# A change to a kernel

A Trainium2 kernel in raw Bass. Each change is traced through the code before it is run; then its result is given, and at the end why.

## The inputs

From the reference program:

~~~python
D_MODEL = 1024
BATCH = 1
SEQ = 256
DEPTH = 1
HEAD_DIM = 64
ROT_DIM = HEAD_DIM // 4
ROPE_THETA = 500000.0
NORM_EPS = 1e-6
NEG_INF = -1e30
BIG = 1e30
A_HEADS = 8
A_BLOCK = 256
A_TOPK = 3
A_QBLOCK = 64
B_HEADS = 8
B_KV_HEADS = 2
B_GROUP = B_HEADS // B_KV_HEADS
CMP_LEN = 32
CMP_STRIDE = 16
CMP_HIDDEN = 256
SLC_BLOCK = 64
SLC_TOPN = 16
WINDOW = 512
B_QBLOCK = 64
PEER_HEADS = 8
PEER_NKEYS = 128
PEER_N = PEER_NKEYS * PEER_NKEYS
PEER_QDIM = 256
PEER_HALF = PEER_QDIM // 2
PEER_TOPK = 16
PEER_CHUNK = 128
A_WIDTH = A_HEADS * HEAD_DIM
B_WIDTH = B_HEADS * HEAD_DIM
B_KV_WIDTH = B_KV_HEADS * HEAD_DIM
N_BRANCH = 2
IN_COLS = 3 * A_WIDTH + B_WIDTH + 6 * B_KV_WIDTH + 3 * B_HEADS + N_BRANCH * D_MODEL
DEPTH_2 = 2
CHUNK = 64
MEM_LEN = 256
SGU_BLOCK = 128
A_GROUPS = 4
A_WIDTH_2 = D_MODEL // 2
A_GROUP_DIM = A_WIDTH_2 // A_GROUPS
POOL_WINDOWS = (2, 4, 8, 16)
B_WIDTH_2 = D_MODEL // 2
B_GROUP_DIM = B_WIDTH_2 // len(POOL_WINDOWS)
C_WIDTH = D_MODEL
CONV_K = 3
def setup_inputs(seed=0):
    out = dict(first_inputs(seed))
    for name, value in second_inputs(seed + 1).items():
        if name != "x":
            out[name + "_2"] = value
    return out
def setup_inputs(seed=0):
    import zlib
    import numpy as np
    out = dict(_drawn_inputs(seed))
    spreads = {}
    factors = {'b_merge': 3.157,
     'a_q_g': 4.745,
     'a_k_g': 4.021,
     'b_q_g': 4.045,
     'b_kc_g': 6.275,
     'b_ks_g': 5.648,
     'b_kw_g': 5.597,
     'cmp_pos_k': 4.902,
     'cmp_k_b1': 8.0,
     'cmp_k_b2': 8.0,
     'cmp_v_b1': 5.91,
     'cmp_v_b2': 3.634,
     'sgu_ln_g_2': 7.22,
     'sgu_ln_b_2': 25.642,
     'sgu_b_2': 3.167,
     'ffn_conv_b_2': 8.0,
     'pool_scale_2': 3.466}
    for name, (base, spread) in spreads.items():
        noise = np.random.default_rng([zlib.crc32(name.encode()), seed]).standard_normal(out[name].shape)
        drawn = base * np.exp(spread * noise) if base else spread * noise
        out[name] = __import__('jax').numpy.asarray(drawn.astype(out[name].dtype))
    for name, factor in factors.items():
        out[name] = (out[name] * factor).astype(out[name].dtype)
    return out
~~~

## The kernel

This version passes the check below. Parts that the changes do not touch are left out, as marked.

~~~python
from contextlib import ExitStack
import numpy as np
import concourse.bass as bass
from concourse import mybir
F32 = mybir.dt.float32
F16 = mybir.dt.float16
U32 = mybir.dt.uint32
ALU = mybir.AluOpType
ACT = mybir.ActivationFunctionType
AXX = mybir.AxisListType.X
P = 128
D = 1024
KT = D // P
T = 256
TT = T // P
# ... lines 16 to 19 left out
SLOT = 2048
# ... lines 21 to 40 left out
PAIRS_HALF = 64
# ... lines 42 to 62 left out
FT_SEVEN = FT - FT_TILED
def up_bank(j):
    return 4 + 2 * (j % 2) if j < FT_TILED + 2 else 2 * (j % 2)
def turn_banks(n, i):
    if n < 2:
        return ((0, 1), (2, 3))[i] if n == 0 else ((4, 5), (0, 1))[i]
    return (0, 1) if i == 0 else (4, 5)
def conv_bank(n):
# ... lines 71 to 78 stand in the diff
            ("c_in", 12), ("c_out", 4),
            ("q1", 4), ("o1", 4), ("ffn1", 33)]
START, SLOTS = {}, 0
for _name, _n in SECTIONS:
    START[_name] = SLOTS
    SLOTS += _n
SMALL = {}
_at = 0
# ... lines 87 to 104 left out
STREAM_PART = 64
# ... lines 106 to 108 left out
        self.eng, self.sem, self.n, self.more = eng, sem, 0, 0
# ... lines 110 to 116 left out
def build(nc, streams, small_d, first_d, second_d, mem_d, x_d, u_rows, v_rows, held_d, kv_scratch, out_d):
    ctx = ExitStack()
    with ctx:
        def sb(name, shape, dt=F32):
            return ctx.enter_context(nc.sbuf_tensor(name, shape, dt))
        def sem(name):
            return ctx.enter_context(nc.semaphore(name))
        ring = sb("ring", [P, RING, SLOT])
        xres = sb("xres", [P, TT, D])
# ... lines 126 to 142 left out
        ps = ctx.enter_context(nc.psum_tensor("ps", [P, 8, 512], F32))
# ... lines 144 to 160 left out
        yT = a1.take(8 * T).rearrange("p (j t) -> p j t", j=8)
        mT = a1.take(8 * T).rearrange("p (j t) -> p j t", j=8)
# ... lines 163 to 186 left out
        memT = mem_raw.rearrange("p (k t) -> p k t", k=KT)
        p_sums = [prob_and_PT[:, 0:4096].rearrange("p (s k n) -> p s k n", s=4, k=4),
                  gT.rearrange("p j t -> p (j t)").rearrange("p (s k n) -> p s k n", s=4, k=4)]
        px_sums = yT.rearrange("p j t -> p (j t)").rearrange("p (s k n) -> p s k n", s=4, k=4)
# ... lines 191 to 195 left out
        kv_stage = a_kv.take(2 * KT * T)
        v0_stage = kv_stage[:, KT * T:].rearrange("p (i n) -> p i n", i=TT)
        k1_stage = yT
        v1_stage = mT.rearrange("p k t -> p (k t)").rearrange("p (i n) -> p i n", i=TT)
# ... lines 200 to 243 left out
        HELD_FREE = START["peer_v"] + HALF_BLOCKS // 2 + -(-(held_at + 2 * SLOT - HALF_BLOCKS * DENSE) // (2 * DENSE))
# ... lines 245 to 282 left out
        slot_done = sem("slot_done")
        x_in, small_in, first_in = [sem(f"x_in_{i}") for i in range(TT)], sem("small_in"), sem("first_in")
# ... lines 285 to 288 left out
        xn_ready, xt_psum = sem("xn_ready"), sem("xt_psum")
# ... lines 290 to 322 left out
        arena_free = sem("arena_free")
        moments_ready, ln_rstd = sem("moments_ready"), sem("ln_rstd")
        tile_psum, q_psum = sem("tile_psum"), sem("q_psum")
        xPT_by_dve, xo_by_dve = sem("xPT_by_dve"), sem("xo_by_dve")
        uv_ready, sgu_psum, ya_ready, yaT_psum = sem("uv_ready"), sem("sgu_psum"), sem("ya_ready"), sem("yaT_psum")
        y2_by_act, y2_by_dve = sem("y2_by_act"), sem("y2_by_dve")
        xb_copied, pooled_ready, pool_psum = sem("xb_copied"), sem("pooled_ready"), sem("pool_psum")
# ... lines 330 to 335 stand in the diff
        xo_psum, xo_ready = sem("xo_psum"), sem("xo_ready")
        ffn_g_copied, ffn_conv_ready, ffn_gelu, ffn_hid = (
            sem("ffn_g_copied"), sem("ffn_conv_ready"), sem("ffn_gelu"), sem("ffn_hid"))
        pads_zero = sem("pads_zero")
        x_sums_ready, w_sums_ready = sem("x_sums_ready"), sem("w_sums_ready")
        first_copied, seven_added = sem("first_copied"), sem("seven_added")
        h_sums_ready, down_w_ready = sem("h_sums_ready"), sem("down_w_ready")
        first_out_ready = sem("first_out_ready")
        c_h_copied, c_ready = sem("c_h_copied"), sem("c_ready")
        units = [("moba", p, i) for p in range(PAIRS) for i in range(TT)] + \
                [("nsa", p, i) for p in range(PAIRS) for i in range(TT)]
        NU = len(units)
        TILES = (1, 0)
        block = ctx.enter_context(nc.Block())
        @block.sync
        def _(sp):
# ... lines 352 to 357 stand in the diff
                first_slot = part * STREAM_PART
                begin = RING if part == 0 else 0
                with sp.Fori(begin // RING, stream.shape[0] // RING) as n:
                    for r in range(RING):
                        sp.wait_ge(slot_done, n * RING + (first_slot - RING + r + 1))
                        sp.dma_start(ring[:, r, :], stream[n * RING + r]).then_inc(loaded[r], 16)
                for r in range(stream.shape[0] % RING):
                    n = stream.shape[0] // RING * RING + r
                    sp.wait_ge(slot_done, first_slot + n - RING + 1)
                    sp.dma_start(ring[:, r, :], stream[n]).then_inc(loaded[r], 16)
            for i in range(TT):
                for hf in range(2):
                    sp.wait_ge(x_ready, 12 + 2 * i + hf + 1)
                    c = slice(512 * hf, 512 * (hf + 1))
                    sp.dma_start(out_d[i * P:(i + 1) * P, c], xres[:, i, c]).then_inc(out_stored, 16)
            sp.wait_ge(out_stored, 64)
        @block.tensor
        def _(pe):
            pos = [0]
            def slot(section=None, k=0, more=0):
                n = pos[0]
                if section is not None:
                    assert n == START[section] + k, (section, k, n)
                pos[0] += 1
                pe.wait_ge(loaded[n % RING], 16 * (n // RING + 1) + more)
                return ring[:, n % RING, :]
            def feature_major(w, bank, act, tiles=(0, 1)):
                for t in tiles:
                    for k in range(KT):
                        ins = pe.matmul(ps[:, bank, t * T:(t + 1) * T],
                                        w[:, k * 2 * P + t * P:k * 2 * P + (t + 1) * P],
                                        act[:, k, :], start=(k == 0), stop=(k == KT - 1))
                return ins
            def token_major(w, bank0, act, k0, kn, first_k, last_k):
                for i in range(TT):
                    for k in range(kn):
                        ins = pe.matmul(ps[:, bank0 + i, :], act[:, k0 + k, i * P:(i + 1) * P],
# ... lines 395 to 397 left out
            def turn_tile(n, i):
                if n < 2:
                    pe.wait_ge(xn_ready, 2 * n + i + 1)
                else:
                    pe.wait_ge(x_ready, 2 * (n - 2) + i + 1)
                source = xn if n < 2 else xres
                for hf, bank in enumerate(turn_banks(n, i)):
                    for k in range(4):
                        c = (4 * hf + k) * P
                        ins = pe.transpose(ps[:, bank, k * P:(k + 1) * P], source[:, i, c:c + P], ident)
                    ins.then_inc(xt_psum, 1)
            def tiles_out(weights, act_of, n, start=range(8), ready=None, bank0=4):
                held = []
                for i in range(TT):
                    for s in range(4):
# ... lines 413 to 416 left out
                        elif s == 3 and n is not None:
                            turn_tile(n, 0)
# ... lines 419 to 444 left out
            def tiles_in(n, weights, banks, between=None, after=None):
                held = []
                for i in range(TT):
# ... lines 448 to 452 left out
                    for s, bank in enumerate(banks):
                        if i == 0:
# ... lines 455 to 457 left out
                            if s == 3:
                                turn_tile(n, 1)
# ... lines 460 to 467 left out
                            ins.then_inc(q_psum, 1)
                        if i == 1 and after and s:
                            after(s - 1)
                    if i == 0 and between:
                        between()
            pe.wait_ge(first_half_in, 16)
            pe.wait_ge(mem_half_in, 16)
# ... lines 475 to 492 stand in the diff
                b0, sums = 4 * (1 - c % 2), p_sums[c % 2]
                x11, x12, x22 = xT[:, 0:4, 0:P], xT[:, 4:8, 0:P], xT[:, 4:8, P:T]
                x1, x2, x3, x4 = (px_sums[:, n] for n in range(4))
                def product(b, half, x, weight):
                    for k in range(4):
                        ins = pe.matmul(ps[:, b0 + b, half * T:(half + 1) * T], x[:, k, :], weight[:, k, :],
                                        start=(k == 0), stop=(k == 3))
                    return ins
                if c < 2:
                    pe.wait_ge(xkv_ready, 1)
                else:
                    pe.wait_ge(proj_added, c - 1)
                w1 = slot("proj", 2 * c).rearrange("p (k n) -> p k n", k=4)
                product(0, 0, x11, w1[:, :, 0:T])
# ... lines 507 to 520 stand in the diff
            pe.wait_ge(first_in, 16)
            for i in range(TT):
                for k in range(KT):
                    ins = pe.matmul(ps[:, 0, 24 * i:24 * (i + 1)], xT[:, k, i * P:(i + 1) * P],
                                    w_bgate[:, k, :], start=(k == 0), stop=(k == KT - 1))
            ins.then_inc(bgate_psum, 1)
            feature_major(slot("bc"), 1, xT).then_inc(slot_done, 1)
            for s in range(4):
# ... lines 529 to 532 left out
                w = slot("mgate_a", s)
                feature_major(w, 3 if s % 2 == 0 else 0, xT).then_inc(slot_done, 1)
# ... lines 535 to 546 left out
            for kv in range(2):
                if kv == 1:
                    pe.wait_ge(qkT_ready, 7)
                for q in range(2):
                    w = slot("cmp", 2 * kv + q)
# ... lines 552 to 566 left out
            def scores(u):
# ... lines 568 to 573 left out
                for r in range(2):
                    rows = slice(HEAD * r, HEAD * (r + 1))
# ... lines 576 to 601 left out
            def values(u):
# ... lines 603 to 606 left out
                c = slice(0, P)
# ... lines 608 to 627 left out
            def fill(n):
                if n < 8:
                    s, t = n // 2, n % 2
                    if t == 0:
                        if s:
                            pe.wait_ge(mgate_ready, 4 + s)
                        fill_slots["gate"] = slot("mgate_b", s)
                    w = fill_slots["gate"]
                    for k in range(KT):
                        ins = pe.matmul(ps[:, 6, t * T:(t + 1) * T], w[:, k * 2 * P + t * P:k * 2 * P + (t + 1) * P],
                                        xT[:, k, :], start=(k == 0), stop=(k == KT - 1))
                    if t == 1:
                        ins.then_inc(slot_done, 1)
                    return
                half, i, kh = (n - 8) // 4, n // 2 % 2, n % 2
# ... lines 643 to 649 stand in the diff
                    ins = pe.matmul(ps[:, 6, :], memT[:, 4 * kh + k, i * P:(i + 1) * P],
                                    fill_slots[kh][:, k * 512:(k + 1) * 512],
                                    start=(kh == 0 and k == 0), stop=(kh == 1 and k == 3))
                if i == 1:
                    ins.then_inc(slot_done, 1)
                elif kh == 1:
                    ins.then_inc(v_psum, 1)
# ... lines 657 to 675 left out
            for s in range(4):
                w = slot("merge", s)
                q, b = s // 2, s % 2
                for j in range(4):
                    for k in range(4):
                        ins = pe.matmul(ps[:, 4 * q + j, b * T:(b + 1) * T],
                                        w[:, k * 512 + j * P:k * 512 + (j + 1) * P],
                                        yT[:, 4 * b + k, :], start=(k == 0), stop=(k == 3))
# ... lines 684 to 687 left out
            tiles_out(lambda s: slot("w_out", s), lambda k, i: mT[:, k, i * P:(i + 1) * P], 1, ready=merged, bank0=0)
# ... lines 689 to 699 left out
            tiles_in(1, lambda s: slot("peer_q", s), QUERY_BANKS[0:4], after=key_scores)
# ... lines 701 to 712 left out
            for h in range(4, PH):
                pe.wait_ge(pq_ready, h - 3 if h < 6 else h - 1)
                w = slot("peer_q", h)
                feature_major(w, QUERY_BANKS[h], xT).then_inc(slot_done, 1)
                key_scores(h - 1)
            pe.wait_ge(x_sparse_ready, 1)
            pe.wait_ge(x_ready, 2)
            for q in range(4):
                for k in (2 * q, 2 * q + 1):
                    for i in range(TT):
                        c = (k % 2) * T + i * P
                        ins = pe.transpose(ps[:, q, c:c + P], xres[:, i, k * P:(k + 1) * P], ident)
                ins.then_inc(xres_T_psum, 1)
# ... lines 726 to 737 stand in the diff
                                            v1_slots[kh][:, k * 512:(k + 1) * 512],
                                            start=(kh == 0 and k == 0), stop=(kh == 1 and k == 3))
                        if i == 1:
# ... lines 741 to 746 stand in the diff
                pe.wait_ge(loaded[place % RING], 16 * (place // RING + 1) + turns * 16)
                return ring[:, place % RING, :]
            def up_block(w, o, n, first=False):
                if not first:
                    pe.wait_ge(expert_gelu, n - 1)
                for k in range(KT):
                    ins = pe.matmul(ps[:, o % 2, 0:DENSE], w[:, (o % 2) * D + k * P:(o % 2) * D + (k + 1) * P],
# ... lines 754 to 763 left out
            def gates(q, b, hf, first=False):
# ... lines 765 to 767 left out
                for t in range(GROUP):
                    for part in range(2):
                        ins = pe.matmul(ps[:, 2 + b, t * HEAD:(t + 1) * HEAD], e2[:, b, t, :],
                                        e1[:, b, part, t, :], start=(part == 0), stop=(part == 1))
# ... lines 772 to 805 left out
            pe.wait_ge(xkv_ready, 16)
# ... lines 807 to 822 left out
            def ab_pool(i):
                for s in range(2):
                    if i == 0:
                        ab_slots["pool", s] = slot("ab_pool", s)
# ... lines 827 to 836 left out
            def ab_v(i):
                for kh in range(2):
                    if i == 0:
                        ab_slots["v", kh] = slot("ab_v", kh)
# ... lines 841 to 857 left out
            for k in range(KT):
                for part, (name, n) in enumerate((("fold", SPARSE_A), ("fold_b", SPARSE_B))):
                    c = (k % 2) * T + (T - SPARSE_A, DENSE)[part]
                    ins = pe.matmul(ps[:, 4 + k // 2, c:c + n], sparse_sum[:, part, k * P:(k + 1) * P], sm(name),
# ... lines 862 to 896 left out
            tiles_out(lambda s: slot("ab_out", s), y2_tile, 3,
                      ready=lambda i, s: pe.wait_ge(y2_by_dve, i + 1))
            def cross(layer):
# ... lines 900 to 929 left out
                tiles_in(3 + 3 * layer, lambda s: slot(f"q{layer}", s), range(4), between=first_scores)
# ... lines 931 to 942 left out
                tiles_out(lambda s: slot(f"o{layer}", s), y2_tile, 4 + 3 * layer, ready=step_out)
            def feed_forward(layer):
                d0 = FT * layer
                name = f"ffn{layer}"
                def up(j):
                    q = FT_SEVEN * layer + j - FT_TILED
                    w = slot(name, j).rearrange("p (k t n) -> p k t n", k=KT, t=2)
# ... lines 950 to 971 left out
                def down(m):
                    w = slot(name, FT + m).rearrange("p (b n) -> p b n", b=4)
# ... lines 974 to 992 left out
                tiles_in(4 + 3 * layer, lambda s: slot(name, s), range(4))
# ... lines 994 to 998 left out
                def tail(s):
                    pe.wait_ge(ffn_hid, d0 + first_tail + 2 * s + 2)
                    return slot(name, FT + FT_PAIRS + s)
# ... lines 1002 to 1005 left out
            tiles_in(5, lambda s: slot("c_in", s), [conv_bank(n) for n in range(4)])
            for n in range(4, 12):
# ... lines 1008 to 1010 left out
                w = slot("c_in", n)
                feature_major(w, conv_bank(n), xT).then_inc(slot_done, 1)
            def convolved(i, s):
                if i == 0:
                    pe.wait_ge(c_ready, 2 * s + 2)
            tiles_out(lambda s: slot("c_out", s), y2_tile, 6, ready=convolved)
            cross(1)
            feed_forward(1)
        @block.scalar
        def _(act):
# ... lines 1021 to 1029 stand in the diff
                    if n == 0:
                        act.wait_ge(x_in[i], 16)
                    else:
# ... lines 1033 to 1049 stand in the diff
            act.wait_ge(bgate_psum, 1)
            act.activation(gb.rearrange("p i n -> p (i n)"), ps[:, 0, 0:48], ACT.Sigmoid).then_inc(gb_ready, 1)
            def merge_gate(n, done, bank):
                act.wait_ge(slot_done, done)
                for t in range(2):
                    a = SMALL["b_merge"][0] + 2 * n + t
                    ins = act.activation(gT[:, 2 * n + t, :], ps[:, bank, t * T:(t + 1) * T],
                                         ACT.Sigmoid, bias=small[:, a:a + 1])
                ins.then_inc(mgate_ready, 1)
            for s in range(4):
                merge_gate(s, START["mgate_a"] + s + 1, 3 if s % 2 == 0 else 0)
            for u in range(7):
                act.wait_ge(qkT_psum, u + 1)
                act.copy(qkT[:, 2 * u:2 * u + 2, :].rearrange("p j t -> p (j t)"), ps[:, 4 + u % 4, :])\
                    .then_inc(qkT_ready, 1)
            for kv in range(2):
                act.wait_ge(slot_done, START["cmp"] + 2 * kv + 2)
# ... lines 1067 to 1085 left out
            def unit_turned(u):
# ... lines 1087 to 1092 left out
                if kind == "nsa":
                    act.copy(pt[:, 8 * P:9 * P], ps[:, 2 * (u % 2), 0:P]).then_inc(probc_copied, 1)
                for a in range(0, k, 4):
                    w = min(4, k - a) * P
                    ins = act.copy(pt[:, a * P:a * P + w], ps[:, 4 + a // 4, 0:w])
                ins.then_inc(probT_ready, 1)
            def fill_copy(n):
                if n % 2 == 0:
                    return
                if n < 8:
                    merge_gate(4 + n // 2, START["mgate_b"] + n // 2 + 1, 6)
                    return
                half, i = (n - 8) // 4, n // 2 % 2
                if i == 0:
                    act.wait_ge(v_psum, half + 1)
                else:
                    act.wait_ge(slot_done, START["v0"] + 2 * half + 2)
                act.copy(v0_stage[:, i, half * 512:(half + 1) * 512], ps[:, 6, :]).then_inc(xkv_ready, 1)
            for u in range(NU + 1):
                if u < NU:
                    unit_exp(u)
                    if u == 6:
                        act.wait_ge(kcT_psum, 1)
                        act.copy(kcT, ps[:, 5, P:2 * P]).then_inc(kcT_ready, 1)
# ... lines 1117 to 1119 left out
            row_squares(1)
            def query_copy(h):
                act.wait_ge(slot_done, START["peer_q"] + h + 1)
                act.copy(pqT[:, 2 * h:2 * h + 2, :].rearrange("p j t -> p (j t)"), ps[:, (4, 5, 2, 3, 4, 5, 4, 5)[h], :])\
                    .then_inc(pq_ready, 1)
            def keys_copy(h):
                act.wait_ge(keys_psum, h + 1)
                act.copy(sc[:, :, 2 * h:2 * h + 2, :],
# ... lines 1128 to 1130 left out
            act.wait_ge(kv_spilled, 32)
# ... lines 1132 to 1136 left out
            for q in range(4):
                ins = act.copy(x_sparse[:, q // 2, (q % 2) * 512:(q % 2 + 1) * 512], ps[:, q, :])
# ... lines 1139 to 1141 left out
                keys_copy(h - 1)
            for q in range(4):
                act.wait_ge(xres_T_psum, q + 1)
                act.copy(xres_T[:, 2 * q:2 * q + 2, :].rearrange("p k t -> p (k t)"), ps[:, q, :])\
                    .then_inc(xres_T_ready, 1)
            keys_copy(PH - 1)
            def gate_exponentials(n):
                act.wait_ge(gate_shift, n + 1)
# ... lines 1150 to 1156 stand in the diff
            for c in range(4):
                act.wait_ge(slot_done, START["k1"] + c + 1)
                act.copy(k1_stage[:, 2 * c:2 * c + 2, :].rearrange("p k t -> p (k t)"), ps[:, 4 + c % 2, :])\
                    .then_inc(xkv_ready, 1)
                if c == 2:
                    gate_exponentials(0)
            spill_second(2, yT.rearrange("p k t -> p (k t)"))
            for half in range(2):
                for i in range(TT):
                    if i == 0:
                        act.wait_ge(v_psum, 2 + half + 1)
                    else:
# ... lines 1169 to 1174 stand in the diff
                else:
                    act.wait_ge(slot_done, m + (START["peer_u"] + 1))
                act.activation(H[:, n, :], ps[:, b, 0:DENSE], ACT.Gelu_apprx_tanh).then_inc(expert_gelu, 1)
            at = 12
            with act.Fori(0, at) as n:
                for b in range(2):
# ... lines 1181 to 1186 stand in the diff
            act.wait_ge(sel_ready, 2)
            act.wait_ge(pairs_in, 16 * (3 + SETS_B))
            with act.Fori(HALF_BLOCKS // 2, EXPERT_BLOCKS // 2) as n:
                for b in range(2):
                    expert_act(n * 2 + b, b, n)
            for c, dots_wanted, done in ((slice(0, PAIRS_HALF), PAIRS_HALF, dot_gelu),
                                         (slice(PAIRS_HALF, CHUNKS), CHUNKS, dot_gelu_b)):
# ... lines 1194 to 1197 left out
            def turned(n, i):
                act.wait_ge(xt_psum, 4 * n + 2 * i + 1)
                act.copy(xT[:, 0:4, i * P:(i + 1) * P],
                         ps[:, turn_banks(n, i)[0], :].rearrange("p (k t) -> p k t", k=4)).then_inc(xT_by_act, 1)
            act.wait_ge(arena_free, 1)
            for q in range(2):
                act.wait_ge(slot_done, START["ab_pool"] + q + 1)
                act.copy(pool_a[:, 2 * q:2 * q + 2, 16:PADT],
                         ps[:, q, :].rearrange("p (g t) -> p g t", g=2)).then_inc(xb_copied, 1)
            def ab_half(c):
                if c == 0:
                    act.wait_ge(slot_done, START["ab_v"] + 2)
# ... lines 1210 to 1215 left out
            for q in range(4):
                act.wait_ge(xt_psum, 8 + q + 1)
                act.copy(xres[:, q // 2, (q % 2) * 512:(q % 2 + 1) * 512], ps[:, (6, 7, 0, 1)[q], :])\
# ... lines 1219 to 1226 left out
            def cross(layer):
                n = 3 + 3 * layer
                def query_copy(i, s):
                    if i == 0:
                        act.wait_ge(q_psum, 4 * layer + s + 1)
                    else:
                        act.wait_ge(slot_done, START[f"q{layer}"] + s + 1)
                    act.copy(xqT[:, 2 * s:2 * s + 2, i * P:(i + 1) * P],
# ... lines 1235 to 1243 left out
                def xturned(i):
                    act.wait_ge(xPT_psum, 4 * layer + 2 * i + 1)
                    act.copy(xPT[:, 0:2].rearrange("p h k t -> p (h k t)"), ps[:, (4, 2)[i], :]).then_inc(xPT_ready, 1)
                def xout(i):
                    act.wait_ge(xo_psum, 4 * layer + 2 * i + 1)
                    act.copy(y2T[:, 0:4, i * P:(i + 1) * P], ps[:, 0, :].rearrange("p (k t) -> p k t", k=4))\
# ... lines 1250 to 1265 left out
            def feed_forward(layer):
                d0, b0 = FT * layer, START[f"ffn{layer}"]
                cv = SMALL["ffn_conv"][0] + layer * FT * 4
                def gate_copy(j):
# ... lines 1270 to 1272 left out
                    act.copy(gpad[:, j % 2, 2:T + 2], ps[:, j, T:2 * T]).then_inc(ffn_g_copied, 1)
                def first_copy(j):
# ... lines 1275 to 1277 left out
                    act.copy(first_of[:, j % 2, :], ps[:, up_bank(j), 0:P]).then_inc(first_copied, 1)
# ... lines 1279 to 1297 left out
                act.copy(first_out, ps[:, 0, :]).then_inc(first_out_ready, 1)
# ... lines 1299 to 1306 left out
            for j in range(KT):
                m, o = j // 2, j % 2
                act.wait_ge(slot_done, START["c_in"] + 3 * m + 2 + o)
# ... lines 1310 to 1312 left out
                act.copy(chs[:, o, :], ps[:, hb, o * T:(o + 1) * T]).then_inc(c_h_copied, 1)
# ... lines 1314 to 1320 left out
        def _(dve):
            step = Count(dve, dve_step)
            link = step.link
            def sums_of_proj(c):
                w1, w2, w3, w4 = (p_sums[c % 2][:, n] for n in range(4))
                wb = []
                for n in (START["proj"] + 2 * c, START["proj"] + 2 * c + 1):
                    dve.wait_ge(loaded[n % RING], 16 * (n // RING + 1))
                    w = ring[:, n % RING, :].rearrange("p (k n) -> p k n", k=4)
                    wb += [w[:, :, 0:T], w[:, :, T:2 * T]]
                w11, w12, w21, w22 = wb
                link(dve.tensor_tensor(w1, w12, w11, ALU.subtract))
                dve.tensor_tensor(w3, w22, w12, ALU.subtract)
                link(dve.tensor_tensor(w2, w22, w1, ALU.subtract))
                dve.tensor_tensor(w4, w21, w2, ALU.subtract).then_inc(proj_w_ready, 1)
# ... lines 1336 to 1346 left out
                    .then_inc(proj_added, 1)
            def rms_rows(n):
                g0 = SMALL["norm_g"][0] + KT * n
                def scaled(i):
                    dve.wait_ge(rstd_ready, 2 * n + i + 1)
                    dve.tensor_scalar(xn[:, i, :], xres[:, i, :], stat[:, 4 + 2 * n + i:5 + 2 * n + i],
                                      None, ALU.mult).then_inc(xn_ready, 1)
# ... lines 1354 to 1360 stand in the diff
                        add_out(i)
                        scaled(i)
                    for hf in range(2):
                        dve.wait_ge(xt_psum, 4 * n + 2 * i + hf + 1)
                        g = small[:, g0 + 4 * hf:g0 + 4 * hf + 4].unsqueeze(2).to_broadcast([P, 4, P])
                        dve.tensor_tensor(xT[:, 4 * hf:4 * hf + 4, i * P:(i + 1) * P],
                                          ps[:, turn_banks(n, i)[hf], :].rearrange("p (k t) -> p k t", k=4), g,
                                          ALU.mult).then_inc(xT_by_dve, 1)
            rms_rows(0)
            dve.wait_ge(xT_by_dve, 4)
            x11, x12 = xT[:, 0:4, 0:P], xT[:, 4:8, 0:P]
            x21, x22 = xT[:, 0:4, P:T], xT[:, 4:8, P:T]
            x1, x2, x3, x4 = (px_sums[:, n] for n in range(4))
            link(dve.tensor_tensor(x1, x21, x22, ALU.add))
# ... lines 1375 to 1380 stand in the diff
                nh = 8 if grp < 3 else 4
                w = nh * HEAD
                chunk = c0 // 512
                dve.wait_ge(proj_added, chunk + 1)
                src = qkv[:, :, c0:c0 + w]
                s_ = sq[:, :, 0:w]
                st = stat[:, 8:8 + TT * nh]
# ... lines 1388 to 1428 left out
            sums_of_proj(2)
            head_norm(0)
            add_proj(1)
            sums_of_proj(3)
# ... lines 1433 to 1439 left out
            sums_of_proj(4)
# ... lines 1441 to 1445 left out
            for kv in range(2):
                dve.wait_ge(slot_done, START["bc"] + 1)
# ... lines 1448 to 1508 left out
            def unit_out(u):
# ... lines 1510 to 1512 left out
                dve.tensor_copy(yT[:, j, i * P:(i + 1) * P], ps[:, 7, 0:P])\
                    .then_inc(y_ready, 1)
            def compressed_keys():
# ... lines 1516 to 1518 left out
                for g in range(2):
                    rows, cols = slice(HEAD * g, HEAD * (g + 1)), slice(HEAD * g, HEAD * (g + 1))
# ... lines 1521 to 1523 left out
            def compressed_norm():
                dve.wait_ge(kc_rstd, 1)
                for g in range(2):
                    rows, cols = slice(HEAD * g, HEAD * (g + 1)), slice(HEAD * g, HEAD * (g + 1))
# ... lines 1528 to 1543 left out
            dve.wait_ge(kv_spilled, 16)
            for q in range(2):
                dve.wait_ge(slot_done, START["merge"] + 2 * q + 2)
                for j in range(4):
# ... lines 1548 to 1552 left out
                    link(dve.tensor_tensor(mT[:, n, :], tmp[:, 0, :], tmp[:, 1, :], ALU.add))
                    dve.memset(mark_cell[:], 0.0).then_inc(merged_ready, 1)
            def add_out(i):
                if i == 0:
                    dve.wait_ge(tile_psum, 1)
                else:
                    dve.wait_ge(slot_done, START["w_out"] + 4)
                for hf in range(2):
                    v = xres[:, i, 512 * hf:512 * (hf + 1)]
# ... lines 1562 to 1604 left out
            dve.wait_ge(kv_spilled, 32)
# ... lines 1606 to 1613 left out
            def pick(i, h0, nh, between=0):
                hs = slice(h0, h0 + nh)
# ... lines 1616 to 1637 left out
            def stage_rows(half):
                link(dve.memset(mark_cell[:], 0.0))
                rows, c = slice(P - SPARSE_A, P), slice(half * PAIRS_HALF // 2, (half + 1) * PAIRS_HALF // 2)
                first, second = (routed[rows, 1, n, half * PAIRS_HALF:(half + 1) * PAIRS_HALF]
# ... lines 1642 to 1646 left out
                if half == 0:
# ... lines 1648 to 1662 left out
            for turn_no, i in enumerate(TILES):
# ... lines 1664 to 1676 left out
                if i == 1:
                    up_rows, b_rows = slice(P - SPARSE_A, P), slice(0, P // 2)
# ... lines 1679 to 1692 left out
            def row_adds(count):
                for m in range(adds_done[0], adds_done[0] + count):
                    f, part = v_fetch(m), m // PAIRS_HALF
                    b = f % ROWS
                    dve.wait_ge(row_in[b], 16 * (f // ROWS + 1))
                    total = sparse_sum[:, part, :]
# ... lines 1699 to 1735 left out
            for hf in range(2):
                dve.wait_ge(expert_gelu, HALF_BLOCKS * (hf + 1))
                if hf:
                    dve.wait_ge(pairs_in, 16 * (3 + SETS_B))
                    weigh(slice(0, PAIRS_HALF), dot_gelu, weight_ready)
# ... lines 1741 to 1752 left out
            weigh(slice(PAIRS_HALF, CHUNKS), dot_gelu_b, weight_b_ready)
            row_adds(CHUNKS - LAST_ADDS - adds_done[0])
            def residual(i, q):
                c = slice(i * P, (i + 1) * P)
# ... lines 1757 to 1759 left out
            dve.wait_ge(slot_done, START["ab_pool"])
# ... lines 1761 to 1816 left out
            def layer_norm(n, done):
                if n == 0:
                    dve.wait_ge(xres_back, 4)
                for i in range(TT):
# ... lines 1821 to 1825 left out
                    if n == 5 and i == 1:
                        for hf in range(2):
# ... lines 1828 to 1831 left out
                            v = xres[:, i, 512 * hf:512 * (hf + 1)]
                            link(dve.tensor_tensor(v, v, ps[:, 4 + 2 * i + hf, :], ALU.add))
                            ins = dve.bn_stats(stat[:, a + 6 * hf:a + 6 * hf + 6], v)
                    else:
                        for hf in range(2):
                            v = xres[:, i, 512 * hf:512 * (hf + 1)]
# ... lines 1838 to 1843 left out
                        for hf in range(2):
                            ins = dve.bn_stats(stat[:, a + 6 * hf:a + 6 * hf + 6], xres[:, i, 512 * hf:512 * (hf + 1)])
# ... lines 1846 to 1849 left out
                    for c in ((slice(0, 512), slice(512, D)) if n == 5 else (slice(0, D),)):
                        v = xres[:, i, c]
# ... lines 1852 to 1857 left out
            layer_norm(0, START["ab_out"] + 4)
            def cross(layer):
# ... lines 1860 to 1889 left out
                layer_norm(3 * layer + 1, START[f"o{layer}"] + 4)
            def feed_forward(layer):
                d0 = FT * layer
                cv = SMALL["ffn_conv"][0] + layer * FT * 4
                b0 = START[f"ffn{layer}"]
# ... lines 1895 to 1966 left out
                def sums_of_out():
                    def half_row(i, hf):
                        return xres[:, i, 512 * hf:512 * (hf + 1)]
# ... lines 1970 to 2004 left out
                layer_norm(3 * layer + 2, START[f"ffn{layer}"] + 33)
# ... lines 2006 to 2026 left out
            layer_norm(3, START["c_out"] + 4)
# ... lines 2028 to 2034 left out
        def _(pool):
            step = Count(pool, pool_step)
            link = step.link
            link(pool.memset(exps[:], -0.5))
            def inv_root(dst, src, n, scale, eps):
                link(pool.tensor_scalar(dst, src, scale, eps, ALU.mult, ALU.add))
                return pool.tensor_tensor(dst, dst, exps[:, 0:n], ALU.pow)
            def row_inverse(n):
                for i in range(TT):
                    c = 2 * n + i
                    pool.wait_ge(squares_ready, c + 1)
# ... lines 2046 to 2065 stand in the diff
                pool.wait_ge(pairs_staged, half + 1)
                pool.dma_start(pairs[0:SPARSE_A, 0, c], pairs_out[SPARSE_A:P, 0, c]).then_inc(pairs_in, 16)
            rows_of(0)
            pool.wait_ge(pairs_in, 16)
            pool.wait_ge(kv_spilled, 32)
            def fetch(table, m, b):
                pool.indirect_dma_start(
# ... lines 2073 to 2105 left out
                else:
                    pool.wait_ge(dot_ready, m - ROWS + 1)
                fetch_u(m)
            for m in range(PAIRS_HALF, CHUNKS):
                if m < PAIRS_HALF + ROWS:
                    pool.wait_ge(dot_ready, CHUNKS - ROWS + 1 + m - PAIRS_HALF)
                else:
                    pool.wait_ge(row_added, m - ROWS + 1)
# ... lines 2114 to 2119 stand in the diff
                    pool.wait_ge(second_ln_in, 16 * n)
                pool.dma_start(second[:, a:a + 2 * D], second_d[:, a:a + 2 * D]).then_inc(second_ln_in, 16)
            def load_kv(layer):
                if layer:
                    pool.wait_ge(kv_in, 16)
                pool.dma_start(kv_all[:, 4096 * layer:4096 * (layer + 1)], kv_scratch[layer]).then_inc(kv_in, 16)
            pool.dma_start(second[:, 0:N_SECOND_EARLY], second_d[:, 0:N_SECOND_EARLY]).then_inc(second_early_in, 16)
# ... lines 2127 to 2140 left out
def _slots_feature(w):
    m = w.shape[1] // 256
    return w.reshape(KT, P, m, 256).transpose(2, 1, 0, 3).reshape(m, P, SLOT)
def _slots_token(w):
    m = w.shape[1] // 512
    return w.reshape(2, 4, P, m, 512).transpose(3, 0, 2, 1, 4).reshape(2 * m, P, SLOT)
def _slots_rows(w):
    m = w.shape[0] // 256
    return w.reshape(m, 2, P, D).transpose(0, 2, 1, 3).reshape(m, P, SLOT)
def _stream(a):
# ... lines 2151 to 2157 left out
    proj = np.concatenate([cols["aq"], cols["ak"], bq, cols["bks"], cols["bkw"], cols["av"],
                           cols["bvs"], cols["bvw"]], 1)
    bc = np.concatenate([cols["bkc"], cols["bvc"]], 1)
    mg = _slots_feature(cols["mgate"])
    cmp_w = [a[n][0].reshape(2, 8, P, 256).transpose(0, 2, 1, 3).reshape(2, P, SLOT)
             for n in ("cmp_k_w1", "cmp_v_w1")]
    up_a = a["w_up_a"][0]
    up_b = a["w_up_b"][0].reshape(2, 4, HEAD, D).transpose(1, 0, 2, 3).reshape(512, D)
    ups = [u.reshape(4, P, 2, 512).transpose(2, 1, 0, 3).reshape(2, P, SLOT) for u in (up_a, up_b)]
    merge = np.stack([ups[0][0], ups[1][0], ups[0][1], ups[1][1]])
    u_t = a["peer_u"][0].reshape(EXPERT_BLOCKS, P, KT, P).transpose(0, 3, 2, 1).reshape(EXPERT_BLOCKS, P, D)
    u_t = u_t.reshape(HALF_BLOCKS, 2, P, D).transpose(0, 2, 1, 3).reshape(HALF_BLOCKS, P, SLOT)
    v_r = a["peer_v"][0].reshape(HALF_BLOCKS, 2, P, D).transpose(0, 2, 1, 3).reshape(HALF_BLOCKS, P, SLOT)
    ab = a["ab_w_in_2"][0]
    kvs = []
# ... lines 2173 to 2180 stand in the diff
        if layer == 1:
            c = a["c_w_in_2"][0].reshape(D, 3, KT, P).transpose(0, 2, 1, 3).reshape(D, 3 * D)
            parts += [_slots_feature(c), _slots_rows(a["c_w_out_2"][0])]
        parts += [_slots_feature(a["xa_wq_2"][layer]),
                  _slots_rows(a["xa_wo_2"][layer])]
        up = a["ffn_w_up_2"][layer].reshape(D, 2, FT, P).transpose(0, 2, 1, 3).reshape(D, 2 * FT * P)
        up, down = _slots_feature(up), _slots_rows(a["ffn_w_down_2"][layer])
        parts += [up, down]
    stream = np.concatenate(parts, 0)
# ... lines 2190 to 2243 left out
def kernel(**inputs):
# ... lines 2245 to 2249 left out
    parts = [stream[s:s + STREAM_PART] for s in range(0, SLOTS, STREAM_PART)]
    arrays = {f"stream_{n}": v for n, v in enumerate(parts)} | {"small_params": _small(a), "first_params": _first(a),
# ... lines 2252 to 2255 left out
    arrays |= {"held_params": _slots_token(a["ab_w_in_2"][0][:, 0:512])}
# ... lines 2257 to 2259 left out
    kv_scratch = nc.dram_tensor("kv_scratch", (2, P, 2 * KT * T), F32, kind="Internal").ap()
    tables = args[len(parts) + 5:]
    build(nc, args[:len(parts)], *args[len(parts):len(parts) + 5], *tables, kv_scratch, out)
    r = run_bass_kernel_spmd(nc, [arrays], core_ids=[0])
    return r.results[0]["out_dram"].reshape(1, T, D)
~~~

## The check

Each version is built for the chip and then run in the instruction-level simulator with its race detector on. The run must end, and the outputs must be finite and agree with the reference within bounds. A version can fail by a data race, a semaphore race, a deadlock, NaN or inf, wrong values, a read of memory that it has not written, or a refusal by the build. The simulator fills memory that was never written with NaN and refuses most reads of bytes that still belong to an earlier tile.

## Change 1, to the kernel above

~~~diff
--- before.py
+++ after.py
@@ -71,8 +71,11 @@
     return ((1, 2, 3), (0, 6, 7))[n // 3 % 2][n % 3]
 XH = 4
 XSCALE = 256.0 ** -0.5
-SECTIONS = [("k0", 4), ("proj", 10), ("bc", 1), ("mgate_a", 4), ("cmp", 4), ("mgate_b", 4),
+K0_FIRST = 2
+KV_EARLY = K0_FIRST + 4
+SECTIONS = [("k0a", K0_FIRST), ("proj", 10), ("bc", 1), ("mgate_a", 4), ("cmp", 4), ("mgate_b", 4),
             ("v0", 4), ("merge", 4), ("w_out", 4), ("peer_q", 8), ("k1", 4), ("v1", 4),
+            ("k0b", 4 - K0_FIRST),
             ("peer_u", HALF_BLOCKS), ("peer_v", HALF_BLOCKS),
             ("ab_pool", 2), ("ab_v", 2), ("ab_out", 4),
             ("q0", 4), ("o0", 4), ("ffn0", 33),
@@ -330,6 +333,7 @@
         xkv_ready, xq_ready = sem("xkv_ready"), sem("xq_ready")
         first_half_in, mem_half_in = sem("first_half_in"), sem("mem_half_in")
         mem_in, kv_spilled, kv_in = sem("mem_in"), sem("kv_spilled"), sem("kv_in")
+        k0b_spilled = sem("k0b_spilled")
         v_psum, kv1_spilled = sem("v_psum"), sem("kv1_spilled")
         xs_psum, xmax_ready, xexp_ready = sem("xs_psum"), sem("xmax_ready"), sem("xexp_ready")
         xprob_ready, xPT_psum, xPT_ready = sem("xprob_ready"), sem("xPT_psum"), sem("xPT_ready")
@@ -352,6 +356,8 @@
             half = SLOT // 2
             sp.dma_start(ring[:, 0, 0:half], streams[0][0][:, 0:half]).then_inc(first_half_in, 16)
             sp.dma_start(ring[:, 0, half:], streams[0][0][:, half:]).then_inc(loaded[0], 16)
+            for i in range(TT):
+                sp.dma_start(xres[:, i, :], x_d[i * P:(i + 1) * P, :]).then_inc(x_in[i], 16)
             for r in range(1, RING):
                 sp.dma_start(ring[:, r, :], streams[0][r]).then_inc(loaded[r], 16)
             for part, stream in enumerate(streams):
@@ -475,18 +481,17 @@
             for k in range(KT):
                 if k == KT // 2:
                     pe.wait_ge(mem_in, 16)
-                    slot("k0", 0)
+                    slot("k0a", 0)
                 for t in range(2):
                     ins = pe.matmul(ps[:, 4 - 2 * t, t * T:(t + 1) * T],
                                     ring[:, 0, k * 2 * P + t * P:k * 2 * P + (t + 1) * P],
                                     memT[:, k, :], start=(k == 0), stop=(k == KT - 1))
             ins.then_inc(slot_done, 1)
-            for s in range(1, 4):
-                if s == 3:
-                    pe.wait_ge(small_in, 16)
-                    for i in range(TT):
-                        turn_tile(0, i)
-                w = slot("k0", s)
+            pe.wait_ge(small_in, 16)
+            for i in range(TT):
+                turn_tile(0, i)
+            for s in range(1, K0_FIRST):
+                w = slot("k0a", s)
                 feature_major(w, 4 + s, memT).then_inc(slot_done, 1)
             pe.wait_ge(xT_by_dve, 4)
             for c in range(5):
@@ -507,14 +512,13 @@
                 w2 = slot("proj", 2 * c + 1).rearrange("p (k n) -> p k n", k=4)
                 product(0, 1, x12, w2[:, :, 0:T]).then_inc(proj_psum, 1)
                 if c == 0:
-                    pe.wait_ge(xkv_ready, 3)
                     pe.wait_ge(proj_x_ready, 1)
                 product(2, 0, x4, w2[:, :, T:2 * T])
+                if c == 0:
+                    pe.wait_ge(xkv_ready, K0_FIRST)
                 pe.wait_ge(proj_w_ready, c + 1)
                 product(1, 0, x1, sums[:, 0]).then_inc(slot_done, 1)
                 product(1, 1, x3, sums[:, 2]).then_inc(slot_done, 1)
-                if c == 0:
-                    pe.wait_ge(xkv_ready, 4)
                 product(3, 0, x2, sums[:, 1])
                 product(2, 1, x22, sums[:, 3]).then_inc(proj_psum, 1)
             pe.wait_ge(proj_added, 4)
@@ -643,7 +647,7 @@
                 if n == 8:
                     pe.wait_ge(mgate_ready, 8)
                 elif kh == 0:
-                    pe.wait_ge(xkv_ready, 4 + (n - 8) // 2)
+                    pe.wait_ge(xkv_ready, K0_FIRST + (n - 8) // 2)
                 if i == 0:
                     fill_slots[kh] = slot("v0", 2 * half + kh)
                 for k in range(4):
@@ -726,12 +730,12 @@
             key_scores(PH - 1)
             for c in range(4):
                 if c >= 2:
-                    pe.wait_ge(xkv_ready, 8 + c - 1)
+                    pe.wait_ge(xkv_ready, KV_EARLY + c - 1)
                 feature_major(slot("k1", c), 4 + c % 2, memT).then_inc(slot_done, 1)
             for half in range(2):
                 v1_slots = [slot("v1", 2 * half + kh) for kh in range(2)]
                 for i in range(TT):
-                    pe.wait_ge(xkv_ready, 8 + 4 + 2 * half + i - 1)
+                    pe.wait_ge(xkv_ready, KV_EARLY + 4 + 2 * half + i - 1)
                     for kh in range(2):
                         for k in range(4):
                             ins = pe.matmul(ps[:, 4 + i, :], memT[:, 4 * kh + k, i * P:(i + 1) * P],
@@ -741,6 +745,9 @@
                             ins.then_inc(slot_done, 1)
                     if i == 0:
                         ins.then_inc(v_psum, 1)
+            for c in range(4 - K0_FIRST):
+                pe.wait_ge(xkv_ready, KV_EARLY + 7 + c)
+                feature_major(slot("k0b", c), 4 + c % 2, memT).then_inc(slot_done, 1)
             pe.wait_ge(xres_T_ready, 2)
             base_u, base_v = START["peer_u"], START["peer_v"]
             def place_wait(place, turns):
@@ -1021,9 +1028,7 @@
             half = KT * T // 2
             act.dma_start(mem_raw[:, 0:half], mem_d[:, 0:half]).then_inc(mem_half_in, 16)
             act.dma_start(mem_raw[:, half:], mem_d[:, half:]).then_inc(mem_in, 16)
-            act.dma_start(xres[:, 0, :], x_d[0:P, :]).then_inc(x_in[0], 16)
             act.dma_start(small[:], small_d).then_inc(small_in, 16)
-            act.dma_start(xres[:, 1, :], x_d[P:T, :]).then_inc(x_in[1], 16)
             act.dma_start(first, first_d).then_inc(first_in, 16)
             def row_squares(n):
                 for i in range(TT):
@@ -1033,17 +1038,16 @@
                         act.wait_ge(x_ready, i + 1)
                     act.activation(xn[:, i, :], xres[:, i, :], ACT.Square,
                                    accum_out=stat[:, 2 * n + i:2 * n + i + 1]).then_inc(squares_ready, 1)
+            row_squares(0)
             k0_stage = mT
-            for s in range(4):
-                act.wait_ge(slot_done, START["k0"] + s + 1)
+            for s in range(K0_FIRST):
+                act.wait_ge(slot_done, START["k0a"] + s + 1)
                 if s == 0:
                     act.copy(k0_stage[:, 0, :], ps[:, 4, 0:T])
                     act.copy(k0_stage[:, 1, :], ps[:, 2, T:2 * T]).then_inc(xkv_ready, 1)
                 else:
                     act.copy(k0_stage[:, 2 * s:2 * s + 2, :].rearrange("p k t -> p (k t)"), ps[:, 4 + s, :])\
                         .then_inc(xkv_ready, 1)
-                if s == 0:
-                    row_squares(0)
             for c in range(5):
                 act.wait_ge(proj_psum, 2 * c + 1)
                 act.copy(p_first[:, c % 2, :], ps[:, 4 * (1 - c % 2), 0:T]).then_inc(proj_first, 1)
@@ -1150,7 +1154,7 @@
                 g = gate.rearrange("p h k -> p (h k)")
                 act.activation(g, g, ACT.Exp).then_inc(gate_exp, 1)
             def spill_second(n, source):
-                act.wait_ge(xkv_ready, 4 * (n + 1))
+                act.wait_ge(xkv_ready, KV_EARLY + 4 * (n - 1))
                 if n == 3:
                     act.wait_ge(kv1_spilled, 16)
                 act.dma_start(kv_scratch[1][:, (n - 2) * KT * T:(n - 1) * KT * T], source).then_inc(kv1_spilled, 16)
@@ -1169,6 +1173,13 @@
                         act.wait_ge(slot_done, START["v1"] + 2 * half + 2)
                     act.copy(v1_stage[:, i, half * 512:(half + 1) * 512], ps[:, 4 + i, :]).then_inc(xkv_ready, 1)
             spill_second(3, mT.rearrange("p k t -> p (k t)"))
+            for c in range(4 - K0_FIRST):
+                act.wait_ge(slot_done, START["k0b"] + c + 1)
+                act.copy(yT[:, 2 * c:2 * c + 2, :].rearrange("p k t -> p (k t)"), ps[:, 4 + c % 2, :])\
+                    .then_inc(xkv_ready, 1)
+            act.wait_ge(xkv_ready, 16)
+            act.dma_start(kv_scratch[0][:, K0_FIRST * 2 * T:KT * T],
+                          yT[:, 0:KT - 2 * K0_FIRST, :].rearrange("p k t -> p (k t)")).then_inc(k0b_spilled, 16)
             def expert_act(n, b, m):
                 if b == 0:
                     act.wait_ge(expert_psum, m + 1)
@@ -1181,6 +1192,7 @@
                     expert_act(n * 2 + b, b, n)
             gate_exponentials(1)
             act.wait_ge(kv1_spilled, 32)
+            act.wait_ge(k0b_spilled, 16)
             with act.Fori(at, HALF_BLOCKS // 2) as n:
                 for b in range(2):
                     expert_act(n * 2 + b, b, n)
@@ -1354,7 +1366,6 @@
                 if n == 0:
                     for i in range(TT):
                         scaled(i)
-                    sums_of_proj(0)
                     dve.wait_ge(small_in, 16)
                 for i in range(TT):
                     if n == 1:
@@ -1375,6 +1386,7 @@
             link(dve.tensor_tensor(x2, x1, x11, ALU.subtract))
             dve.tensor_tensor(x3, x11, x21, ALU.subtract)
             dve.tensor_tensor(x4, x12, x2, ALU.subtract).then_inc(proj_x_ready, 1)
+            sums_of_proj(0)
             sums_of_proj(1)
             def head_norm(grp):
                 c0 = 512 * grp
@@ -2046,20 +2058,18 @@
                     inv_root(stat[:, 4 + c:5 + c], stat[:, c:c + 1], 1, 1.0 / D, NORM_EPS).then_inc(rstd_ready, 1)
             row_inverse(0)
             HALF_KV = KT * T
-            def spill(n, source):
-                pool.wait_ge(xkv_ready, 4 * (n + 1))
-                if n:
-                    pool.wait_ge(kv_spilled, 16 * n)
-                part = slice(HALF_KV * (n % 2), HALF_KV * (n % 2 + 1))
-                pool.dma_start(kv_scratch[n // 2][:, part], source).then_inc(kv_spilled, 16)
-            spill(0, mT.rearrange("p k t -> p (k t)"))
+            pool.wait_ge(xkv_ready, K0_FIRST)
+            pool.dma_start(kv_scratch[0][:, 0:K0_FIRST * 2 * T],
+                           mT[:, 0:2 * K0_FIRST, :].rearrange("p k t -> p (k t)")).then_inc(kv_spilled, 16)
             for grp in range(4):
                 n = 16 if grp < 3 else 8
                 pool.wait_ge(qk_squares, grp + 1)
                 inv_root(stat[:, 24:24 + n], stat[:, 8:8 + n], n, 1.0 / HEAD, NORM_EPS).then_inc(qk_rstd, 1)
             pool.wait_ge(kc_square, 1)
             inv_root(stat[:, 41:42], stat[:, 40:41], 1, 1.0 / HEAD, NORM_EPS).then_inc(kc_rstd, 1)
-            spill(1, kv_stage[:, HALF_KV:])
+            pool.wait_ge(xkv_ready, KV_EARLY)
+            pool.wait_ge(kv_spilled, 16)
+            pool.dma_start(kv_scratch[0][:, HALF_KV:], kv_stage[:, HALF_KV:]).then_inc(kv_spilled, 16)
             row_inverse(1)
             def rows_of(half):
                 c = slice(half * PAIRS_HALF // 2, (half + 1) * PAIRS_HALF // 2)
@@ -2114,6 +2124,7 @@
                 fetch_v(m)
             pool.wait_ge(arena_free, 1)
             pool.wait_ge(kv1_spilled, 32)
+            pool.wait_ge(k0b_spilled, 16)
             def load_ln(n):
                 a = N_SECOND_EARLY + 2 * D * n
                 if n:
@@ -2173,8 +2184,8 @@
     for layer in range(2):
         kv = a["xa_wkv_2"][layer]
         kvs.append((_slots_feature(kv[:, 0:D]), _slots_token(kv[:, D:])))
-    parts = [kvs[0][0], _slots_token(proj), _slots_feature(bc), mg[0:4], *cmp_w, mg[4:8], kvs[0][1], merge,
-             _slots_rows(a["w_out"][0]), _slots_feature(a["peer_wq"][0]), *kvs[1],
+    parts = [kvs[0][0][0:K0_FIRST], _slots_token(proj), _slots_feature(bc), mg[0:4], *cmp_w, mg[4:8], kvs[0][1], merge,
+             _slots_rows(a["w_out"][0]), _slots_feature(a["peer_wq"][0]), *kvs[1], kvs[0][0][K0_FIRST:],
              u_t, v_r,
              _slots_feature(ab[:, 1024:1536]), _slots_token(ab[:, 512:1024]), _slots_rows(a["ab_w_out_2"][0])]
     for layer in range(2):
~~~

### Trace

1. Hunks, in order.
   - SECTIONS: `k0` (4) splits into `k0a` (2) and `k0b` (2, after `v1`). `K0_FIRST` = 2, `KV_EARLY` = 6.
   - New semaphore `k0b_spilled`.
   - Sync queue now loads `xres` (semaphores `x_in`) before ring slots 1 and up.
   - PE: `turn_tile(0, i)` (banks 0 to 3) runs directly after slot 0 of k0a, then slot 1 (bank 5).
   - PE projection c = 0: waits on `xkv_ready` move and shrink to 2.
   - PE v0, k1, v1: `xkv_ready` thresholds renumbered; k0b added in banks 4 and 5.
   - ACT: two `x_d` loads removed; `row_squares(0)` moved ahead of the k0 copies; copy loop cut to 2.
   - ACT: spill threshold renumbered; k0b copies into `yT`; one DMA to `kv_scratch[0]`; wait on `k0b_spilled`.
   - DVE: `sums_of_proj(0)` moved after x4.
   - Pool: spills rewritten, wait on `k0b_spilled` added.
   - Host stream: parts reordered.

2. Slot numbering. Old sections before `peer_u`: 4+10+1+4+4+4+4+4+4+8+4+4 = 55. New: 2+10+1+4+4+4+4+4+4+8+4+4+2 = 55. `START["peer_u"]` is unchanged, and the host list places `kvs[0][0][K0_FIRST:]` after `*kvs[1]`, matching k0b. Projection slots start at 2 instead of 4; `sums_of_proj` derives its ring places from START and `slot` asserts its own counter against START, so they agree.

3. `xkv_ready` totals. k0a gives 2, v0 gives 4 (total 6 = `KV_EARLY`), k1 gives 4 (10), v1 gives 4 (14), k0b gives 2 (16). The unchanged `pe.wait_ge(xkv_ready, 16)` is reachable and now means all copies. `spill_second(2)` waits 10 and `spill_second(3)` waits 14; both match.

4. k1, v1 and k0b banks. k1 c=2 reuses bank 4 and waits 7, the first k1 copy. v1 half 0, i=0 uses bank 4 and waits 9, the copy of k1 c=2. k0b c=0 uses bank 4 and waits 13, the copy of v1 half 1, i=0; c=1 uses bank 5 and waits 14, the last v1 copy. Each bank is evacuated before reuse.

5. Does the k0b copy overwrite `yT` while the k1 spill reads it? `spill_second(3)` holds `act.wait_ge(kv1_spilled, 16)`, and ACT reaches the k0b copies after that, so the first spill has landed. The copies fill `yT[:, 0:4]`; the DMA reads `yT[:, 0:KT - 4]` = 4×256 = 1024 columns into `kv_scratch[0][:, 1024:2048]`, right for features 4 to 7. ACT waits `xkv_ready` 16 before issuing, so the copies have completed.

6. Readers of `kv_scratch[0]`: Pool waits `k0b_spilled` 16 before `load_kv`, and earlier `kv_spilled` 32 for the other two pieces. The first piece is `mT[:, 0:4]`, columns 0:1024; the v0 piece is columns 2048:4096. No overlap, no gap. Who rewrites `memT` after v1 lies in lines left out.

7. Projection c = 0. `b0` = 4. Product 0 writes bank 4, which holds k0 slot 0, tile t=0; `pe.wait_ge(xkv_ready, 1)` follows its copy. Product 1 writes bank 5, which holds k0a slot 1; the moved wait for 2 comes before it. Product 2 writes bank 6 and product 3 bank 7, which k0a no longer uses. The dropped waits for 3 and 4 are therefore not missed here.

8. DVE order: x4 with `proj_x_ready`, then `sums_of_proj(0)` with `proj_w_ready`. PE's first c = 0 product incs need neither; it then waits `proj_x_ready`, then `proj_w_ready`. No cycle appears. ACT's `row_squares(0)` needs only `x_in`, which the sync queue supplies with no wait in front.

9. Slot 0 and the transposes. The matmul target is `ps[:, 4 - 2 * t, t * T:(t + 1) * T]`: t=0 in bank 4, columns 0:256; t=1 in bank 2, columns 256:512. ACT drains the latter with `act.copy(k0_stage[:, 1, :], ps[:, 2, T:2 * T])`. `turn_banks(0, 1)` returns `(2, 3)`, so `turn_tile(0, 1)` writes four 128-column transposes over all of bank 2, including columns 256:512. Question: what makes these transposes come after that copy?

10. PE's waits before them are `small_in` (a DMA) and `pe.wait_ge(xn_ready, 2)`. `xn_ready` comes from DVE `scaled(1)`, which waits `rstd_ready` 2, from Pool's `row_inverse(0)`, which waits `squares_ready` 2, from ACT's `row_squares(0)`.

11. Before the change, `row_squares(0)` stood inside the copy loop after the s = 0 copies, so the strict FIFO on ACT put the bank 2 copy before the squares, and the chain in step 10 carried that order to PE. After the change `row_squares(0)` precedes the loop. ACT issues both squares, then waits `slot_done` 1, then copies. The chain now leaves ACT ahead of the copy, so nothing in it reports the copy finished. The first wait on `xkv_ready` in PE is in the projection, after `turn_tile`.

12. Concrete schedule: `xres` arrives early, squares finish, DVE raises `xn_ready` to 2 while PE is still in slot 0's matmuls. PE ends slot 0, increments `slot_done`, and runs straight into the transposes of tile 0 (banks 0, 1), then tile 1 into bank 2, while ACT is only starting two copies: bank 4 first, then bank 2. The Trainium skill's PSUM page states that TensorE writing and ScalarE reading one bank and quadrant at once is a collision the hardware does not arbitrate, and the bytes themselves also conflict. Even on a slow schedule no semaphore orders the pair.

13. Remaining: `turn_tile(0, 0)` uses banks 0 and 1, untouched by k0a. Slot 1 uses bank 5, first use. Operands of the new ACT copies and DMA are legal (PSUM to SBUF, SBUF to DRAM).

14. Forecast: the missing order between ACT's read of bank 2 and PE's transposes into bank 2 is present on every schedule and comes near the start, so the race detector should meet it before wrong values in the first `k0` block could be compared. Other checked places close. A data race is expected.

Verdict before the run: it fails with a data race (chance of passing: 4 in 100).

### Result

The version failed with a data race.

~~~text
PsumBankConflict: PSUM bank conflict (core 0): PE WRITE(ps) and the earlier Activation READ(ps) both use PSUM bank 2, partitions 0-31, and nothing orders them: the earlier instruction is Activation instruction #8 and engine PE is only synchronized with Activation instructions through #6.
Prior Instruction I-6809 : ACT TensorCopy out=[dt.float32@arena_set+7152:[[34816, 128], [1, 256]]] in=[dt.float32@ps_set+1280:[[4096, 128], [1, 256]]]  update:S[xkv_ready]++1
Current Instruction I-336 :  PE Matmult wait:S[xn_ready]>=2 out=[dt.float32@ps_set+1024:[[4096, 128], [1, 128]]] in=[dt.float32@small_set:[[1598, 128], [1, 128]], dt.float32@arena_set+10480:[[34816, 128], [1, 128]]] start_tensor_calc=True stop_tensor_calc=True is_transpose=True tile_size=(128, 128) tile_position=(0, 0) 
~~~

## Trying a fix

Steps 9 to 11 already found this fault. Activation instruction #8 is the `ps[:, 2, T:2 * T]` copy that raises `xkv_ready`; PE's `xn_ready` >= 2 covers Activation only through #6, the squares. A repair must make `turn_tile(0, 1)` wait for `xkv_ready` 1, leaving `row_squares(0)` early.

~~~diff
--- before.py
+++ after.py
@@ -490,4 +490,6 @@
             pe.wait_ge(small_in, 16)
             for i in range(TT):
+                if i == 1:
+                    pe.wait_ge(xkv_ready, 1)
                 turn_tile(0, i)
             for s in range(1, K0_FIRST):
~~~

The increment sits on the bank 2 copy, so the wait orders PE's transposes after it. ACT needs only `x_in` and `slot_done` 1 to get there, both available, so no cycle forms. The second `xkv_ready` increment follows PE's slot 1, which follows this wait, so the count is safe. The remaining risk is a hidden second fault: left-out lines may reuse `memT` or `yT` before the late k0b work is finished. Chance of passing: 77 in 100.

The patched version passed the check.

The run confirms that `pe.wait_ge(xkv_ready, 1)` before `turn_tile(0, 1)` removes the conflict and adds no deadlock; the patched version was not run on a chip. It is a cure: tile 1's transposes now follow the bank 2 copy. It gives up the overlap of those transposes with the s = 0 copies. The try's "must" is too strong: a wait is not the only repair. Tile t=1 of slot 0 could instead go to bank 6 and be copied from there, since PE waits for `xkv_ready` 1 before product 2 writes that bank. The forecast's risk about `memT` and `yT` was a guess at left-out lines; no complaint came, but no run tested those hunks alone.

## Why change 1 failed

The deciding rule is the Trainium skill's PSUM page: a TensorE write and a ScalarE read of one bank and quadrant at once raise an error, and the hardware does not arbitrate. A run on a chip could thus go wrong too (not run). Before the change, `row_squares(0)` stood behind the s = 0 copies on ACT, so the chain through `squares_ready` and `rstd_ready` protected bank 2 without a wait of its own.

The trace in hindsight. The forecast was right. Step 11 decided it, building on 9 and 10, and these hold.

Recounted: 55 slots before `peer_u` both ways, `xkv_ready` 2+4+4+4+2 = 16, and `kv_scratch[0]` pieces 0:1024, 1024:2048 and 2048:4096.

Step 6 left the rewriting of `memT` to omitted lines. The patched version, which adds only the wait before `turn_tile(0, 1)`, raised no complaint there or about the dropped waits of step 7.

To carry over. When an instruction is moved ahead of a read of PSUM or SBUF on the same queue, check whether a later writer of that bank or those bytes relied on the moved instruction's semaphore chain to come after the read, and look for another wait that still orders them.
